# A change to a kernel

A Trainium2 kernel in raw Bass. Each change is traced through the code before it is run; then its result is given, and at the end why.

## The inputs

From the reference program:

~~~python
D_MODEL = 1024
BATCH = 1
SEQ = 1024
DEPTH = 1
DEC_BATCH = 8
DEC_SEQ = 4
PAST_LEN = 512
PAGE_SIZE = 128
H_M = 4
DK_M = 128
DV_M = 128
W_M = H_M * DV_M
H_F = 8
DH_F = 64
W_F = H_F * DH_F
D_FF = -(-8 * D_MODEL // (3 * 256)) * 256
PLE_DIM = 256
CHUNK = 128
Q_BLOCK = 128
EPS = 1e-6
F_SCALE = DH_F ** -0.5
K_SCALE_M = DK_M ** -0.5
SPLIT_SIZES = (W_M, W_M, W_M, W_M, H_M, H_M, W_F, W_F, W_F, H_F, D_MODEL, D_MODEL)
D_IN = sum(SPLIT_SIZES)
kernel_name = 'mlstm_fox_gated_hybrid_step'
_drawn_inputs = setup_inputs
def setup_inputs(seed: int = 0) -> dict:
    key = jax.random.key(seed)
    ks = iter(jax.random.split(key, 48))
    f32 = jnp.float32
    def nrm(shape, scale):
        return jax.random.normal(next(ks), shape, f32) * scale
    n_pages = PAST_LEN // PAGE_SIZE
    n_used = DEC_BATCH * n_pages
    n_pool = n_used + n_used // 4
    page_table = jax.random.permutation(next(ks), n_pool)[:n_used].reshape(DEC_BATCH, n_pages).astype(jnp.int32)
    return {
        'x_prompt': nrm((BATCH, SEQ, D_MODEL), 1.0),
        'x_sample': nrm((DEC_BATCH, DEC_SEQ, D_MODEL), 1.0),
        'p_prompt': nrm((DEPTH, BATCH, SEQ, PLE_DIM), 1.0),
        'p_sample': nrm((DEPTH, DEC_BATCH, DEC_SEQ, PLE_DIM), 1.0),
        'cache_k': nrm((DEPTH, n_pool, PAGE_SIZE, H_F, DH_F), 1.0),
        'cache_v': nrm((DEPTH, n_pool, PAGE_SIZE, H_F, DH_F), 1.0),
        'cache_logf': jax.nn.log_sigmoid(2.5 + nrm((DEPTH, n_pool, PAGE_SIZE, H_F), 1.0)),
        'state_C': nrm((DEPTH, DEC_BATCH, H_M, DK_M, DV_M), 0.1),
        'state_n': nrm((DEPTH, DEC_BATCH, H_M, DK_M), 0.1),
        'state_m': nrm((DEPTH, DEC_BATCH, H_M), 1.0),
        'page_table': page_table,
        'g_mix': 1.0 + nrm((DEPTH, D_MODEL), 0.02),
        'w_in': nrm((DEPTH, D_MODEL, D_IN), D_MODEL ** -0.5),
        'b_mi': nrm((DEPTH, H_M), 0.1),
        'b_mf': jnp.linspace(3.0, 6.0, H_M, dtype=f32)[None, :] + nrm((DEPTH, H_M), 0.1),
        'b_ff': jnp.linspace(1.0, 4.0, H_F, dtype=f32)[None, :] + nrm((DEPTH, H_F), 0.1),
        'g_mh': 1.0 + nrm((DEPTH, H_M, DV_M), 0.02),
        'g_qn': 1.0 + nrm((DEPTH, DH_F), 0.02),
        'g_kn': 1.0 + nrm((DEPTH, DH_F), 0.02),
        'w_pa': nrm((DEPTH, W_M, D_MODEL), W_M ** -0.5),
        'w_pb': nrm((DEPTH, W_F, D_MODEL), W_F ** -0.5),
        'w_out': nrm((DEPTH, D_MODEL, D_MODEL), D_MODEL ** -0.5),
        'g_ffn': 1.0 + nrm((DEPTH, D_MODEL), 0.02),
        'w_gu': nrm((DEPTH, D_MODEL, 2 * D_FF), D_MODEL ** -0.5),
        'w_down': nrm((DEPTH, D_FF, D_MODEL), D_FF ** -0.5),
        'g_ple': 1.0 + nrm((DEPTH, D_MODEL), 0.02),
        'w_ple_gate': nrm((DEPTH, D_MODEL, D_MODEL), D_MODEL ** -0.5),
        'w_ple_proj': nrm((DEPTH, PLE_DIM, D_MODEL), PLE_DIM ** -0.5),
    }
def setup_inputs(seed=0):
    import zlib
    import numpy as np
    out = dict(_drawn_inputs(seed))
    spreads = {}
    factors = {'g_mh': 8.0, 'g_qn': 8.0, 'g_kn': 2.798, 'g_ffn': 4.319, 'g_ple': 8.0}
    for name, (base, spread) in spreads.items():
        noise = np.random.default_rng([zlib.crc32(name.encode()), seed]).standard_normal(out[name].shape)
        drawn = base * np.exp(spread * noise) if base else spread * noise
        out[name] = jnp.asarray(drawn.astype(out[name].dtype))
    for name, factor in factors.items():
        out[name] = (out[name] * factor).astype(out[name].dtype)
    return out
~~~

## The kernel

This version passes the check below. Parts that the changes do not touch are left out, as marked.

~~~python
from contextlib import ExitStack
import concourse.bass as bass
from concourse import mybir
F32 = mybir.dt.float32
F32R = mybir.dt.float32r
BF16 = mybir.dt.bfloat16
I32 = mybir.dt.int32
ALU = mybir.AluOpType
ACT = mybir.ActivationFunctionType
AX = mybir.AxisListType
P = 128
D = 1024
KC = D // P
SEQ = 1024
# ... lines 15 to 20 left out
HM, DM = 4, 128
HF, DH = 8, 64
W = 512
NCH = SEQ // P
# ... lines 25 to 35 left out
def program(nc, a, o):
    ctx = ExitStack()
    with ctx:
# ... lines 39 to 123 left out
        k_in = take("k_in", [P, NCH + 1, DM])
        v_in = take("v_in", [P, NCH + 1, DM])
# ... lines 126 to 198 left out
        raw, wha, wla, gs, after = [], [], [], [], []
# ... lines 200 to 237 left out
        for f, where in enumerate((t_base, t_base + 2 * FSZ, t_base + 4 * FSZ, t_base + 6 * FSZ, t1_at, late, late + 2 * FSZ)):
# ... lines 239 to 270 left out
        for j, (where, h_where) in enumerate(((t3x_at, wf_end), (t1_at, t1_at + 3 * D * 4), (late, late + 3 * D * 4))):
# ... lines 272 to 329 left out
        dve_own = sem("dve_own")
# ... lines 331 to 371 left out
        kv_in = sem("kv_in")
# ... lines 373 to 388 left out
        den_mm = sem("den_mm")
# ... lines 390 to 458 left out
        t_done = again("t_done")
        t_hi = again("t_hi")
        t_lo = again("t_lo")
        o_mm = again("o_mm")
# ... lines 463 to 467 left out
        t_lo2 = again("t_lo2")
# ... lines 469 to 524 left out
        spare = again("spare")
# ... lines 526 to 530 left out
        def plane(q):
            return o["zA"][q * T:(q + 1) * T, :] if q < 2 else o["v_all"]
# ... lines 533 to 596 left out
        def _(sp):
# ... lines 598 to 606 left out
            def store_unit(u):
# ... lines 608 to 610 left out
                sp.dma_start(plane(u // XTILES)[i * P:i * P + rows, :], stage[0:rows, u % 3]).then_inc(unit_st[u % 3], 16)
# ... lines 612 to 615 left out
                load_x(t, 0)
                load_x(t, 1)
            load_group(1)
            for u in range(XTILES):
                store_unit(u)
            load_group(2)
            for u in range(XTILES, 2 * XTILES):
                store_unit(u)
            sp.wait_ge(rows_done, 1)
            RS = o["rows"]
            sp.dma_start(RS[0:HM, :], lfm[:]).then_inc(rows_out, 16)
            sp.dma_start(RS[HM:2 * HM, :], igm[:]).then_inc(rows_out, 16)
            sp.dma_start(RS[2 * HM:3 * HM, :], mlf[:]).then_inc(rows_out, 16)
            sp.dma_start(RS[3 * HM:3 * HM + HF, :], gt[64:64 + HF, :]).then_inc(rows_out, 16)
            sp.dma_start(o["m_prompt"][0].rearrange("b h -> h b"), m_row[:, SEQ - 1:SEQ], allow_slow_non_contiguous=True).then_inc(misc_out, 16)
            sp.dma_start(o["m_sample"][0].rearrange("b h -> h b"), m_row[:, SEQ + DS - 1::DS], allow_slow_non_contiguous=True).then_inc(misc_out, 16)
            sp.wait_ge(col_done, 1)
            sp.dma_start(o["logf_prompt"][0, 0].rearrange("(c p) h -> p c h", p=P), col[:, 0:NCH, 64:64 + HF], allow_slow_non_contiguous=True).then_inc(misc_out, 16)
            sp.dma_start(o["logf_sample"][0].rearrange("b s h -> (b s) h"), col[0:NS, NCH, 64:64 + HF]).then_inc(misc_out, 16)
            sp.wait_ge(rows_out, 64)
            sp.wait_ge(misc_out, 64)
            def load_chunk(n, src):
                j = slot_of(n) if n < 4 + 3 * HM else n % 2
                before = n - 3 if n < 4 + 3 * HM else 13 + n - 16 if n < 18 else n - 2
                if before >= 0:
                    sp.wait_ge(f_lo, before + 1)
                sp.dma_start(fraw[j][:], w_v[:, :, src:src + P]).then_inc(fw_in[j], 16)
            for n in range(3):
                load_chunk(n, n * P)
            for u in range(2 * XTILES, 3 * XTILES):
                store_unit(u)
            load_chunk(3, 3 * P)
            for i in range(3):
                sp.wait_ge(unit_st[i], 16 * XTILES)
            end_phase(sp)
# ... lines 651 to 660 stand in the diff
                    sp.wait_ge(qs_done, g)
                sp.wait_ge(f_st[slot_of(g)], 16 if g < 3 else 32)
                sp.dma_start(qT[:], o["zT"][(M_Q + g) * P:(M_Q + g + 1) * P, :]).then_inc(q_in, 16)
            def load_rows(g):
                if g:
                    sp.wait_ge(head_done, g)
                for r, buf in enumerate((rB, aB, nmB)):
                    sp.dma_start(buf[:], o["rows"][g + r * HM:g + r * HM + 1, :].partition_broadcast(P).rearrange("p a t -> p (a t)")).then_inc(rows_in, 16)
                sp.dma_start(cst[:], a["state_C"][0][:, g:g + 1].rearrange("b a d e -> d (b a) e")).then_inc(cs_in, 16)
            def load_chunks2(g):
                for j, src in enumerate((OFF_FQ + g * P, OFF_FQ + W + g * P, OFF_MO + g * P)):
                    load_chunk(4 + 3 * g + j, src)
            def store_fox(g):
                sp.wait_ge(n2_done, 2 * g + 1)
                sp.dma_start(o["zT"][(FOX_Q + g) * P:(FOX_Q + g + 1) * P, :], fout[0][:]).then_inc(f_st[0], 16)
                sp.wait_ge(n2_done, 2 * g + 2)
                sp.dma_start(o["kT"][g * P:(g + 1) * P, :], fout[1][:]).then_inc(f_st[1], 16)
            load_rows(0)
            load_kv(0)
            sp.dma_start(nst_in[:], a["state_n"][0].rearrange("b h d -> (b h) d")).then_inc(nst_ld, 16)
            load_q(0)
            load_chunks2(0)
            for g in range(1, HM):
                load_chunks2(g)
                load_q(g)
                load_kv(g)
                load_rows(g)
                store_fox(g - 1)
            def load_chunk3(n):
                load_chunk(n, OFF_GA + (n - FIRST) * P)
            def load_qk(g):
                if g:
                    sp.wait_ge(qk_lo, 2 * g)
                rows = slice(g * DH, (g + 1) * DH)
                for src, buf in ((o["zT"][FOX_Q * P:(FOX_Q + 4) * P, :], qd), (o["kT"], kd)):
                    for half in range(2):
                        sp.dma_start(buf[half * DH:(half + 1) * DH, :], src[rows, 0:SEQ]).then_inc(qk3_in, 16)
            def load_v(g):
                if g:
                    sp.wait_ge(v_in3, g)
                sp.dma_start(v3[:], plane(2)[0:SEQ, g * DH:(g + 1) * DH].rearrange("(i p) d -> p i d", p=P)).then_inc(v3_in, 16)
# ... lines 702 to 708 left out
            def load_pages(g, first, last):
                for n in range(first, last):
                    at_p = g * GB * PAGES + n
                    page = sp.value_load(ptb[0:1, at_p:at_p + 1], min_val=0, max_val=NPOOL - 1)
                    sp.dma_start(kvg[:, n // PAGES, n % PAGES, :], a["cache_kv"][bass.ds(page, 1)].rearrange("a p n -> p (a n)")).then_inc(kvg_in[g], 16)
# ... lines 714 to 748 left out
            sp.wait_ge(tp_mm, NCH * HF)
            load_pages(0, 14, 16)
            store_y(HF - 1)
            sp.wait_ge(misc_out, 96)
            end_phase(sp)
            begin_phase(sp, 4)
            sp.dma_start(qT4[:], o["zT"][FOX_Q * P:(FOX_Q + 4) * P, SEQ:T].rearrange("(c p) t -> p c t", p=P)).then_inc(s4_in, 16)
            sp.dma_start(kT4[:], o["kT"][:, SEQ:T].rearrange("(c p) t -> p c t", p=P)).then_inc(s4_in, 16)
            sp.dma_start(v4[:], o["v_all"][SEQ:T, :]).then_inc(s4_in, 16)
            for n in range(FILL_END[1] + 3, FIRST + CHUNKS):
                load_chunk3(n)
            sp.wait_ge(cleared, 1)
            sp.sem_inc(started, 1)
            sp.dma_start(gv[:], a["gains"]).then_inc(gv_in, 16)
            sp.wait_ge(y_st, 16 * HF)
            sp.dma_start(yst5[:, :, 0:SEQ], o["yT"].rearrange("(c p) t -> p c t", p=P)[:, :, 0:SEQ]).then_inc(y5_in, 16)
            sp.wait_ge(o4_mm, 1)
            load_pages(1, 0, GB * PAGES)
            def load_piece(n, j, src, k):
                sp.wait_ge(w_split, n + 1)
                sp.dma_start(raw[j][:].rearrange("p (k n) -> p k n", k=k), src).then_inc(w_ld[j], 16)
            def chunked(name):
                return a[name][0].rearrange("(k p) n -> p k n", p=P)
            def load_gates(slot, row):
                sp.dma_start(gs[slot][:], o["zT"][bass.ds(row, P), :] if not isinstance(row, int) else o["zT"][row:row + P, :]).then_inc(g5_in[slot], 16)
            for n in range(2):
                sp.wait_ge(f_lo, FIRST + CHUNKS - 1 + n)
                load_piece(n, n, chunked("w_pb")[:, :, n * 256:(n + 1) * 256], 4)
            sp.wait_ge(f_st[0], 16 * (5 + CHUNKS // 2))
            load_gates(0, 12 * P)
            sp.wait_ge(o4_mm, 2)
            sp.dma_start(hst5[:], o["hT"].rearrange("(c p) t -> p c t", p=P)).then_inc(h5_in, 16)
            sp.dma_start(mo5[:], o["zT"][0:W, :].rearrange("(c p) t -> p c t", p=P)).then_inc(mo5_in, 16)
            sp.wait_ge(f_st[1], 16 * (5 + CHUNKS // 2))
            load_gates(1, 13 * P)
            for c in range(2, KC):
# ... lines 785 to 790 stand in the diff
                    sp.wait_ge(y5_lo, NT)
                if c >= 4:
# ... lines 793 to 807 stand in the diff
            def load_hidden(n):
                for j in range(2):
                    cols = slice(j * FF + n * P, j * FF + (n + 1) * P)
                    sp.dma_start(rawG[:] if n == 0 and j == 0 else rawA[n % 2][:, j], chunked("w_gu")[:, :, cols]).then_inc(ra_ld[n % 2], 16)
            def store_hidden(n):
                sp.wait_ge(h1_done, 2 * n + 2)
                sp.wait_ge(h2_done, 2 * n + 2)
                rows = o["hf"][n * P:(n + 1) * P, :].rearrange("p (t h i) -> p h t i", t=NT, h=2)
                for h in range(2):
                    sp.dma_start(rows[:, h], thirds(hst[n % 2][:, h])).then_inc(hf_st[n % 2], 16)
            for c in range(KC):
                load_piece(8 + c, c % 2, chunked("w_out")[:, :, c * P:(c + 1) * P], KC)
                if c == 1:
                    sp.wait_ge(a_mm, 36)
                    sp.dma_start(pin[:], a["pT"].rearrange("(k p) t -> p k t", p=P)).then_inc(p_in, 16)
                    sp.dma_start(pjr[:], chunked("w_ple_proj")).then_inc(pj_in, 16)
                    sp.wait_ge(t_done, 30)
                    load_hidden(0)
                if c >= 4:
                    store_x(c - 4)
            for c in range(4, KC):
                store_x(c)
            for u in range(NT * KC):
                c, t = u // NT, u % NT
                projected(sp, u)
                sp.dma_start(o["pjT"][c * P:(c + 1) * P, cut(t)], pjs[:, u % 3, :]).then_inc(pj_st[u % 3], 16)
            sp.wait_ge(t2_done, 4)
            sp.wait_ge(xf_lo[3], 4)
            load_hidden(1)
            for n in range(2, PAIRS):
                sp.wait_ge(wf_lo, 7 * (n - 1))
                load_hidden(n)
                store_hidden(n - 2)
            def load_down(n):
                t, k, j = n // NFF, n % NFF, n % 3
                if n == 0:
# ... lines 844 to 853 left out
            def load_gate7(j):
# ... lines 855 to 858 left out
                sp.dma_start(gwr[j % 2][:].rearrange("p (k n) -> p k n", k=KC), chunked("w_ple_gate")[:, :, j * P:(j + 1) * P]).then_inc(gw_in[j % 2], 16)
# ... lines 860 to 900 left out
        def _(pool):
# ... lines 902 to 967 left out
            def load_forget(b):
                for i in range(PAGES):
                    page = pool.value_load(ptb[0:1, b * PAGES + i:b * PAGES + i + 1], min_val=0, max_val=NPOOL - 1)
                    pool.dma_start(lfT[b * HF:(b + 1) * HF, i * PAGE:(i + 1) * PAGE],
                                   a["cache_lfT"][bass.ds(page, 1)].rearrange("a h s -> (a h) s")).then_inc(lfp_in, 16)
# ... lines 973 to 999 left out
            for s, n in ((w_split, 2), (b_done, 6), (a_mm, 12), (t_done, 6), (o_mm, 6), (x5_done, 3), (t_lo2, 1), (sum5, 3)):
                pool.sem_inc(s, n)
            pool.sem_inc(cleared, 1)
# ... lines 1003 to 1005 left out
            def split_piece(n, count, j, hi, lo):
                pool.wait_ge(w_ld[j], count * 16)
                pool.sem_inc(spare, 1)
# ... lines 1009 to 1011 left out
            def low_t2(c):
                pool.wait_ge(t_hi, 3 * c + 3)
                nc.gpsimd.tensor_tensor(tl[:, c, cut(2)], tmp[:, 2, :], th[:, c, cut(2)].bitcast(F32), ALU.subtract).then_inc(t_lo2, 1)
# ... lines 1015 to 1028 left out
            pool.wait_ge(t_lo, 2 * KC)
            pool.wait_ge(t_lo2, KC + 1)
# ... lines 1031 to 1038 left out
            for c in range(KC - 2):
                for t in range(NT):
                    add_squares(NT * c + t)
                pool.wait_ge(o_mm, NT * c + 9)
# ... lines 1043 to 1100 left out
        def _(act):
# ... lines 1102 to 1162 left out
            for j, (lo, n, name) in enumerate(((0, HM, "b_mi"), (32, HM, "b_mf"), (64, HF, "b_ff"))):
# ... lines 1164 to 1166 left out
            for half in range(2):
                for j, name in enumerate(("g_qn", "g_kn")):
# ... lines 1169 to 1200 left out
            def gate_store(n, row):
                j = slot_of(n)
                act.wait_ge(f_out, 3 * n + 3)
                act.dma_start(o["zT"][row * P:(row + 1) * P, :], fout[j][:]).then_inc(f_st[j], 16)
# ... lines 1205 to 1212 left out
            for g in range(HM):
                c0 = 4 + 3 * g
# ... lines 1215 to 1223 left out
                gate_high(c0 + 1)
                gate_out(c0, 0)
                gate_out(c0, 1)
                gate_high(c0 + 2)
                gate_out(c0, 2)
                mean_out(g, 0)
                gate_out(c0 + 1, 0)
                mean_out(g, 1)
                act.wait_ge(den_mm, g + 1)
                nc.scalar.activation(dd[:, SEQ:], pS[:, NS:2 * NS], ACT.Abs)
                nc.scalar.activation(dd[:, 0:SEQ], pB[:], ACT.Abs).then_inc(abs_done, 1)
                gate_out(c0 + 1, 1)
# ... lines 1236 to 1239 left out
                gate_out(c0 + 1, 2)
                mean_out(g, 3)
                gate_high(c0 + 3)
                gate_out(c0 + 2, 0)
                mean_out(g, 4)
                gate_out(c0 + 2, 1)
# ... lines 1246 to 1251 left out
                gate_out(c0 + 2, 2)
                gate_store(c0 + 2, g)
# ... lines 1254 to 1320 left out
                act.wait_ge(o4_mm, g + 1)
                act.wait_ge(rc4, g + 1)
                if g:
                    act.wait_ge(ot4_mm, g)
                nc.scalar.activation(o4s[:], BANK[2 + g][:], ACT.Identity, scale=mx4[:, g, 3:4]).then_inc(o4_out, 1)
            for f in range(UNITS4):
                gate_out3(IN3 // 2 + f)
                if f in (3, 12):
                    exp4(f // 12)
                if f in (5, 14):
                    scale4(f // 14)
            act.wait_ge(cleared, 1)
            act.sem_inc(started, 1)
            act.wait_ge(y5_in, 16)
            act.wait_ge(y4_done, 2)
            for t in range(NT):
                nc.scalar.copy(acth[:, 4:8, cut(t)], yst5[:, :, cut(t)]).then_inc(y5_hi, 1)
            def sigmoid5(c):
                act.wait_ge(g5_in[c % 2], 16 * (c // 2) + 16)
                nc.scalar.activation(gs[c % 2][:], gs[c % 2][:], ACT.Sigmoid).then_inc(g5_sig, 1)
            sigmoid5(0)
            sigmoid5(1)
            act.wait_ge(mo5_in, 16)
            for h in range(HM):
                nc.scalar.activation(mo5[:, h, :], mo5[:, h, :], ACT.Sigmoid).then_inc(mo_sig, 1)
            for n in range(HM * NT):
                h, t = n // NT, n % NT
                act.wait_ge(hss_mm, n + 1)
                nc.scalar.activation(rvm[:, h, t * TW:(t + 1) * TW], BANK[4 + n % 4][:, 0:TW], ACT.Ln, scale=1.0 / DM, bias=epsc[:]).then_inc(hln, 1)
            sigmoid5(2)
            sigmoid5(3)
            for h in range(HM):
                act.wait_ge(hln, NT * h + NT)
                nc.scalar.activation(rvm[:, h, :], rvm[:, h, :], ACT.Exp, scale=-0.5).then_inc(hrv, 1)
            sigmoid5(4)
# ... lines 1356 to 1363 stand in the diff
                    nc.scalar.activation(gs[c % 2][:], gs[c % 2][:], ACT.Sigmoid).then_inc(g5_sig, 1)
                    for t in range(NT):
                        act.wait_ge(t_done, g * 12 + 3 * c + t + 1 + 6)
                        act.sem_inc(spare, 1)
                        nc.scalar.copy(th[:, bass.ds(g * 4 + c, 1), t * TW:(t + 1) * TW].rearrange("p a t -> p (a t)"), tmp[:, t, :]).then_inc(t_hi, 1)
            def high_weight(n, f):
                act.wait_ge(ra_ld[n % 2], 32 * (n // 2 + 1))
                if f in (1, 3, 4):
                    act.wait_ge(ws_done, 4 * n + 3)
                if f == 6:
                    act.wait_ge(ws_done, 4 * n + 4)
                if n:
                    act.wait_ge(p_mm, 14 * (n - 1) + 2 * f + 2)
                nc.scalar.copy(wfh[:, f].rearrange("p (k n) -> p k n", k=4), weight_form(n, f)).then_inc(wf_hi, 1)
            for c in range(KC):
                if c == 1:
                    act.wait_ge(p_in, 16)
                    for k in range(2):
                        nc.scalar.copy(pTh[:, k, :], pin[:, k, :]).then_inc(pt7_hi, 1)
                if c == 2:
                    act.wait_ge(pj_in, 16)
                    for k in range(2):
                        nc.scalar.copy(pjh[:, k, :], pjr[:, k, :]).then_inc(pj_hi, 1)
                if c == 4:
                    act.wait_ge(pt7_lo, 2)
                    act.wait_ge(pj_lo, 2)
                for f in {4: (0, 1, 2), 5: (3, 4), 6: (5, 6)}.get(c, ()):
                    high_weight(0, f)
                for t in range(NT):
                    act.wait_ge(x5_done, 3 * c + t + 4)
                    act.wait_ge(sum5, 3 * c + t + 1)
                    nc.scalar.activation(sqt[:, t, :], XR[:, c, cut(t)], ACT.Square).then_inc(sq5, 1)
            for t in range(NT):
                act.wait_ge(ss5_mm, t + 1)
                nc.scalar.activation(rv[t][:], BANK[4 + t][:, 0:TW], ACT.Ln, scale=1.0 / D, bias=epsc[:]).then_inc(act_own, 1)
# ... lines 1399 to 1496 left out
        def _(dve):
# ... lines 1498 to 1573 left out
            for g in range(HM):
# ... lines 1575 to 1581 left out
                dve.wait_ge(kv_in, 64 * g + 64)
                nc.vector.scalar_tensor_tensor(out=kws[:], in0=k_in[0:NS, NCH:NCH + 1, :].to_broadcast([NS, DB, DM]), scalar=DM ** -0.5,
                                               in1=rB[0:NS, SEQ + DS - 1::DS].unsqueeze(2).to_broadcast([NS, DB, DM]),
                                               op0=ALU.mult, op1=ALU.mult)
                nc.vector.scalar_tensor_tensor(out=kw[:], in0=k_in[:, 0:NCH, :], scalar=DM ** -0.5,
# ... lines 1587 to 1676 left out
                for j in range(2):
                    ins = nc.vector.tensor_copy(qz[j * DH:(j + 1) * DH, c, :, 2 * c + j, :], qT4[j * DH:(j + 1) * DH, c, :].rearrange("p (b t) -> p b t", t=DS))
            ins.then_inc(qz_done, 1)
            for g in range(2):
                dve.wait_ge(l4_mm, g + 1)
                own.step(nc.vector.tensor_reduce(mx4[:, g, 0:1], lg4[:, 0:n + NS], AX.X, ALU.max))
                nc.vector.tensor_scalar(mx4[:, g, 1:2], mx4[:, g, 0:1], -1.0, None, ALU.mult).then_inc(nb4, 1)
                dve.wait_ge(e4_done, g + 1)
                nc.vector.reciprocal(mx4[:, g, 3:4], mx4[:, g, 2:3]).then_inc(rc4, 1)
                dve.wait_ge(tp4_mm, g + 1)
                if g:
                    dve.wait_ge(o4_mm, g)
                nc.vector.tensor_copy(pT4[0:NS, PAGES, :], pB[0:NS, 512:512 + P])
                nc.vector.tensor_copy(pT4[:, 0:PAGES, :].rearrange("p a b -> p (a b)"), pB[:, 0:512]).then_inc(pt4_done, 1)
                dve.wait_ge(ot4_mm, g + 1)
                out_v = lg4[:, 0:W].rearrange("p (c b h t) -> p c b h t", c=4, b=GB, h=HF)
                for c in range(4):
                    for j in range(2):
                        ins = nc.vector.tensor_copy(yst5[j * DH:(j + 1) * DH, c, SEQ + g * GB * DS:SEQ + (g + 1) * GB * DS].rearrange("p (b t) -> p b t", t=DS),
                                                    out_v[j * DH:(j + 1) * DH, c, :, 2 * c + j, :])
                ins.then_inc(y4_done, 1)
            dve.wait_ge(cleared, 1)
            dve.sem_inc(started, 1)
            for t in range(NT):
                dve.wait_ge(y5_hi, t + 1)
                nc.vector.tensor_tensor(actl[:, 4:8, cut(t)], yst5[:, :, cut(t)], acth[:, 4:8, cut(t)].bitcast(F32), ALU.subtract).then_inc(y5_lo, 1)
            def norm_mlstm(h):
                dve.wait_ge(hrv, h + 1)
                own.step(nc.vector.scalar_tensor_tensor(out=rvm[:, h, :], in0=hst5[:, h, :], scalar=gv[:, h:h + 1], in1=rvm[:, h, :],
                                                        op0=ALU.mult, op1=ALU.mult))
                nc.vector.tensor_tensor(rvm[:, h, :], rvm[:, h, :], mo5[:, h, :], ALU.mult).then_inc(hm_done, 1)
            def low_mlstm(h):
                dve.wait_ge(hm_hi, h + 1)
                nc.vector.tensor_tensor(actl[:, h, :], rvm[:, h, :], acth[:, h, :].bitcast(F32), ALU.subtract).then_inc(hm_lo, 1)
            dve.wait_ge(gv_in, 16)
# ... lines 1712 to 1726 stand in the diff
                    return
                dve.wait_ge(t_hi, g * 12 + u + 1)
                at_c = (slice(None), bass.ds(g * 4 + c, 1), slice(t * TW, (t + 1) * TW))
                nc.vector.tensor_tensor(tl[at_c].rearrange("p a t -> p (a t)"), tmp[:, t, :],
                                        th[at_c].rearrange("p a t -> p (a t)").bitcast(F32), ALU.subtract).then_inc(t_lo, 1)
            with dve.Fori(0, 2) as g:
                own.enter(g, 12)
                for u in range(12):
                    c, t = u // 3, u % 3
                    if t == 0:
                        dve.wait_ge(g5_sig, g * 4 + c + 1 + KC)
                    dve.wait_ge(a_mm, g * 12 + u + 1 + 12)
                    if t == 2:
                        dve.wait_ge(t_lo2, g * 4 + c + 1)
                        dve.sem_inc(spare, 1)
                    own.step(nc.vector.tensor_tensor(tmp[:, t, :], BANK[u % 4][:, 0:TW], gs[c % 2][:, t * TW:(t + 1) * TW], ALU.mult))
                    nc.vector.tensor_tensor(tmp[:, t, :], tmp[:, t, :], tpart[:, bass.ds(g * 4 + c, 1), t * TW:(t + 1) * TW].rearrange("p a t -> p (a t)"),
                                            ALU.add).then_inc(t_done, 1)
                    if u > 0:
                        low_t(g, u - 1)
                low_t(g, 11)
                own.leave(2)
            dve.wait_ge(xr_in, 64)
            def low_weights(forms):
                for f in forms:
                    dve.wait_ge(wf_hi, f + 1)
                    nc.vector.tensor_tensor(wfl[:, f].rearrange("p (k n) -> p k n", k=4), weight_form(0, f),
                                            wfh[:, f].rearrange("p (k n) -> p k n", k=4).bitcast(F32), ALU.subtract).then_inc(wf_lo, 1)
                    if f == 2:
                        dve.wait_ge(wf_lo, 3)
                        nc.vector.tensor_tensor(blocks_of(0)[1], blocks_of(0)[1], weight_form(0, 1), ALU.subtract).then_inc(ws_done, 1)
            for c in range(KC):
                if c == 2:
                    for k in range(2):
                        dve.wait_ge(pt7_hi, k + 1)
# ... lines 1762 to 1773 left out
                low_weights({5: (0, 1, 2), 6: (3, 4), 7: (5, 6)}.get(c, ()))
                for t in range(NT):
                    u = 3 * c + t
                    dve.wait_ge(o_mm, u + 7)
# ... lines 1778 to 1910 left out
        def _(pe):
# ... lines 1912 to 1966 left out
            def gate_unit(n, t, half=None):
                j, u = slot_of(n) if n < 4 + 3 * HM else n % 2, 3 * n + t
                if half != 1:
                    if t == 0:
                        pe.wait_ge(f_lo, n + 1)
                    if u < 2:
                        pe.wait_ge(unit_out, 3 * XTILES)
                    else:
                        pe.wait_ge(f_out, u - 1)
                m = 0 if half != 1 else 3 * KC // 2
                for k in range(KC) if half is None else range(half * KC // 2, (half + 1) * KC // 2):
                    for w, x in ((fwh, acth), (fwh, actl), (fwl, acth)):
                        ins = nc.tensor.matmul(BANK[u % 2][:, 0:TW], w[j][:, k, :], x[:, k, cut(t)], start=m == 0, stop=m == 3 * KC - 1)
                        m += 1
                if half != 0:
                    ins.then_inc(f_mm, 1)
            def mean_unit(g, s):
                pe.wait_ge(f_out, 3 * (4 + 3 * g) + s + 1)
                if g or s:
                    pe.wait_ge(n2_ln, 6 * g + s)
                else:
                    pe.wait_ge(gcur_done, 1)
                nc.tensor.matmul(pQ[:, 0:TW], blk[:], sqn[:, s // 3, cut(s % 3)], start=True, stop=True).then_inc(n2_mm, 1)
            for n in range(4):
                for t in range(NT):
                    gate_unit(n, t)
# ... lines 1993 to 1995 left out
            for g in range(HM):
                c0 = 4 + 3 * g
                pe.wait_ge(kv_in, 64 * g + 64)
                if g:
                    pe.wait_ge(head_done, g)
                for i in range(NCH):
                    nc.tensor.transpose(pB[:, i * P:(i + 1) * P], k_in[:, i, :], ident[:])
                nc.tensor.transpose(pS[:, NS:2 * NS], k_in[0:NS, NCH, :], ident[0:NS, 0:NS]).then_inc(tk_mm, 1)
                gate_unit(c0, 0)
                gate_unit(c0, 1)
                pe.wait_ge(kt_done, g + 1)
                pe.wait_ge(qs_done, g + 1)
                for c in range(NCH):
                    nc.tensor.matmul(pA[:, c * P:(c + 1) * P], kT[:, c * P:(c + 1) * P], qT[:, c * P:(c + 1) * P], start=True, stop=True)
                nc.tensor.matmul(pS[0:NS, 0:NS], kT[:, SEQ:], qT[:, SEQ:], start=True, stop=True).then_inc(s_mm, 1)
                pe.wait_ge(kw_done, g + 1)
                for c in range(NCH):
                    nc.tensor.matmul(pB[:, c * P:(c + 1) * P], kw[:, c, :], v_in[:, c, :], start=True, stop=True)
                pe.wait_ge(sws_done, g + 1)
                for c in range(NCH):
                    ins = nc.tensor.matmul(pS[:, 2 * NS + c:2 * NS + c + 1], kw[:, c, :], ones[:, 0:1], start=True, stop=True)
                ins.then_inc(u_mm, 1)
                gate_unit(c0, 2)
                mean_unit(g, 0)
                gate_unit(c0 + 1, 0)
                mean_unit(g, 1)
                pe.wait_ge(sw_done, g + 1)
                pe.wait_ge(c_done, g + 1)
                for c in range(NCH):
                    t = slice(c * P, (c + 1) * P)
                    nc.tensor.matmul(pA[:, t], v_in[:, c, :], sw[:, t], start=True, stop=c == 0)
                    if c > 0:
                        nc.tensor.matmul(pA[:, t], states[:, c - 1, :], qs[:, t], start=False, stop=True)
                nc.tensor.matmul(pB[:, 0:P], ones[:], sw[:, 0:P], start=True, stop=True)
                nc.tensor.matmul(pB[:, P:512], ones[:], dn[:, P:512], start=True, stop=True)
                nc.tensor.matmul(pB[:, 512:], ones[:], dn[:, 512:], start=True, stop=True)
                pe.wait_ge(cs_in, 16 * g + 16)
                nc.tensor.matmul(pS[:, 0:NS], v_in[0:NS, NCH, :], sw[0:NS, SEQ:], start=True, stop=False)
                for b in range(DB):
                    nc.tensor.matmul(pS[:, b * DS:(b + 1) * DS], cst[:, b, :], qs[:, SEQ + b * DS:SEQ + (b + 1) * DS],
                                     start=False, stop=b == DB - 1)
                nc.tensor.matmul(pS[:, NS:2 * NS], ones[0:NS, :], sw[0:NS, SEQ:], start=True, stop=False)
                nc.tensor.matmul(pS[:, NS:2 * NS], ones[:], nqs[:], start=False, stop=True).then_inc(den_mm, 1)
                gate_unit(c0 + 1, 1)
# ... lines 2040 to 2051 stand in the diff
            pe.wait_ge(head_done, HM)
            pe.wait_ge(n2_ln, 6 * HM)
            nc.tensor.transpose(pQ[0:HM * (DB + 1), 0:P], nout[:], ident[:]).then_inc(n_mm, 1)
            end_phase(pe)
            def logits3(g, i):
                if i == 0:
                    pe.wait_ge(qk_lo, 2 * g + 2)
                free = 8 * g if i < 2 else 8 * g + i - 1 if i < 4 else 8 * g + i
                if free:
                    pe.wait_ge(nb_done, free)
                out = lg_bank(i)
                q = qst[:, g % 2, i * P:(i + 1) * P]
                n = (i + 1) * P
                for c in range(0, n, 512):
                    w = min(512, n - c)
                    last = c + w == n
                    nc.tensor.matmul(out[:, c:c + w], q, khh[:, g % 2, c:c + w], start=True, stop=False)
                    ins = nc.tensor.matmul(out[:, c:c + w], q, klo[:, g % 2, c:c + w], start=False, stop=not last)
                    if last:
                        ins = nc.tensor.matmul(out[:, n - P:n], identb[:], maskb[:], start=False, stop=True)
                ins.then_inc(lg_mm, 1)
            def turn_p3(g, i):
                pe.wait_ge(p_done, 8 * g + i + 1)
                free = 8 * g if i < 2 else 8 * g + i - 1 if i < 4 else 8 * g + i
                if free:
                    pe.wait_ge(pt_out, free)
                for j in range(i + 1):
                    ins = nc.tensor.transpose(tp_bank(i)[:, j, :], lg[:, i % 2, j * P:(j + 1) * P], ident[:])
                ins.then_inc(tp_mm, 1)
            def values3(g, m):
                pe.wait_ge(pt_out, 8 * g + 2 * m + 2)
                if m == 0:
                    pe.wait_ge(v_in3, g + 1)
                    if g:
                        pe.wait_ge(y_done, 2 * g - 1)
                if m == 2 and g:
# ... lines 2088 to 2095 left out
            def fill(done, count):
                for h in range(done, done + count):
                    gate_unit(FIRST + h // 6, h // 2 % 3, h % 2)
# ... lines 2099 to 2143 left out
            def values4(g):
                pe.wait_ge(pt4_done, g + 1)
                nc.tensor.matmul(BANK[2 + g][:], pT4[0:NS, PAGES, :], v4[:], start=True, stop=False)
                for i in range(PAGES):
                    for b in range(GB):
                        rows = slice(b * NS, (b + 1) * NS)
                        ins = nc.tensor.matmul(BANK[2 + g][rows, :], pT4[:, i, rows], kvg[:, b, i, W:], start=False, stop=i == PAGES - 1)
                ins.then_inc(o4_mm, 1)
            def turn_out4(g):
                pe.wait_ge(o4_out, g + 1)
                for c in range(4):
                    ins = nc.tensor.transpose(lg4[:, c * P:(c + 1) * P], o4s[:, c * P:(c + 1) * P], ident[:])
                ins.then_inc(ot4_mm, 1)
            for f in range(UNITS4):
                if f == 4:
                    pe.wait_ge(consts, 5)
                    pe.wait_ge(y_done, 2 * HF)
                    pe.wait_ge(qz_done, 1)
                    pe.wait_ge(grp_done, 1)
                    logits4(0)
                if f == 5:
                    turn_p4(0)
                if f == 6:
                    values4(0)
                if f == 7:
                    turn_out4(0)
                if f == 13:
                    pe.wait_ge(y4_done, 1)
                    logits4(1)
                if f == 14:
                    turn_p4(1)
                if f == 15:
                    values4(1)
                if f == 16:
                    turn_out4(1)
# ... lines 2179 to 2187 stand in the diff
                return ins
            def act_tile(first, t):
                return [lambda k, b=b: b[:, first + k, t * TW:(t + 1) * TW] for b in (acth, actl)]
            def halves(slot, half):
                return [lambda k, b=b: b[slot][:, k * 256 + half * P:k * 256 + (half + 1) * P] for b in (wha, wla)]
            def chunks8(pair, slot):
                return [lambda k, b=b: b[slot][:, k * P:(k + 1) * P] for b in pair]
            for c in range(KC):
                if c % 2 == 0:
                    pe.wait_ge(w_split, c // 2 + 3)
                for t in range(NT):
                    u = 3 * c + t
                    if c == 0:
                        pe.wait_ge(y5_lo, t + 1)
                    if u >= 4:
                        pe.wait_ge(b_done, u + 3)
                    product(BANK[u % 4][:, 0:TW], halves(c // 2 % 2, c % 2), act_tile(4, t), range(4)).then_inc(b_mm, 1)
                if c == 1:
                    for n in range(HM * NT):
                        h, t = n // NT, n % NT
                        pe.wait_ge(hsq, h + 1)
                        if n >= 4:
# ... lines 2210 to 2215 stand in the diff
                    c, t = u // 3, u % 3
                    if u % 6 == 0:
                        pe.wait_ge(w_split, g * 2 + 4 + c // 2 + 3)
                    pe.wait_ge(t_done, g * 12 + u + 3)
                    product(BANK[u % 4][:, 0:TW], halves(c // 2, c % 2), act_tile(0, t), range(4)).then_inc(a_mm, 1)
# ... lines 2221 to 2234 stand in the diff
                    nc.tensor.matmul(BANK[4 + t][:, 0:TW], ones[:], rv[t][:], start=True, stop=True).then_inc(ss5_mm, 1)
            pe.wait_ge(pt7_lo, 2)
            pe.wait_ge(pj_lo, 2)
            for u in range(NT * KC):
                c, t = u // NT, u % NT
                if u in (2, 3):
                    pe.wait_ge(x5_done, 3 * KC + u - 2 + 1)
                if u >= 4:
                    projected(pe, u - 4)
                product(bank_proj(u), [lambda k, b=b: b[:, k, c * P:(c + 1) * P] for b in (pjh, pjl)],
                        [lambda k, b=b: b[:, k, cut(t)] for b in (pTh, pTl)], range(2)).then_inc(pj_mm, 1)
                if u == 2:
                    sums5()
            def form_product(n, f, s):
                q = 2 * f + s
                if n == 0 and q < 8:
                    if q < 4:
                        projected(pe, NT * KC - (2, 1, 4, 4)[q])
                    if q == 4:
                        pe.wait_ge(rv_done, NT)
                    if q == 7:
                        projected(pe, NT * KC - 3)
                elif q < 8:
                    pe.wait_ge(ev_done, event(n - 1, ("v7", "w", "u1", "g2")[f], s))
                elif q < 10:
                    pe.wait_ge(s1_done, 2 * n + s + 1)
                else:
                    pe.wait_ge(ev_done, event(n, ("v6", "c11")[f - 5], s))
                w, x = (wfh, wfl), (xfh, xfl)
                out = bank_p(n, f, s)
                for k in range(4):
                    if n == 0 and s == 0:
                        pe.wait_ge(xf_lo[f], k + 1)
                    for i, j in ((0, 0), (0, 1), (1, 0)):
                        ins = nc.tensor.matmul(out, w[i][:, f, k * P:(k + 1) * P], x[j][f][:, k, sub(s)],
# ... lines 2270 to 2294 left out
            def gates7(t):
# ... lines 2296 to 2298 left out
                for c in range(KC):
# ... lines 2300 to 2308 left out
                    product(bank_gate(v), [lambda k, b=b: b[:, c, k * P:(k + 1) * P] for b in (gwh, gwl)],
# ... lines 2310 to 2331 left out
    both = _np.concatenate([laid["x_prompt"].reshape(SEQ, D), laid["x_sample"].reshape(NS, D)], 0)
# ... lines 2333 to 2354 left out
~~~

## The check

Each version is built for the chip and then run in the instruction-level simulator with its race detector on. The run must end, and the outputs must be finite and agree with the reference within bounds. A version can fail by a data race, a semaphore race, a deadlock, NaN or inf, wrong values, a read of memory that it has not written, or a refusal by the build. The simulator fills memory that was never written with NaN and refuses most reads of bytes that still belong to an earlier tile.

## Change 1, to the kernel above

~~~diff
--- before.py
+++ after.py
@@ -651,10 +651,13 @@
             def load_kv(g):
                 c = slice(g * DM, (g + 1) * DM)
                 if g:
+                    sp.wait_ge(den_mm, g)
+                for q, buf in enumerate((k_in, v_in)):
+                    sp.dma_start(buf[:, 0:NCH, :], plane(q)[0:SEQ, c].rearrange("(i p) d -> p i d", p=P)).then_inc(kv_in, 16)
+                if g:
                     sp.wait_ge(us_mm, g)
                 for q, buf in enumerate((k_in, v_in)):
                     sp.dma_start(buf[0:NS, NCH, :], plane(q)[SEQ:T, c]).then_inc(kv_in, 16)
-                    sp.dma_start(buf[:, 0:NCH, :], plane(q)[0:SEQ, c].rearrange("(i p) d -> p i d", p=P)).then_inc(kv_in, 16)
             def load_q(g):
                 if g:
                     sp.wait_ge(s_mm, g)
@@ -785,6 +788,8 @@
                 if c % 2 == 0 and c < 6:
                     n = c // 2 + 1
                     load_piece(n, n % 2, chunked("w_pb")[:, :, n * 256:(n + 1) * 256], 4)
+                if c >= 6:
+                    load_piece(c - 2, c % 2, chunked("w_pa")[:, :, (c - 6) * 256:(c - 5) * 256], 4)
                 sp.wait_ge(b_done, 3 * c + 3)
                 load_gates(c % 2, (12 + c) * P)
                 if c == 4:
@@ -793,15 +798,14 @@
                     k = 2 * (c - 4)
                     sp.dma_start(XR[:, k:k + 2, :], a["xT"].rearrange("(k p) t -> p k t", p=P)[:, k:k + 2, :]).then_inc(xr_in, 16)
             sp.wait_ge(b_done, 6 + 3 * KC - 3)
-            with sp.Fori(0, 2) as g:
-                for j in range(2):
-                    c = sp.snap(g * 512 + j * 256)
-                    load_piece(g * 2 + 4 + j, j, chunked("w_pa")[:, :, bass.ds(c, 256)], 4)
-                    for i in range(2):
-                        row = sp.snap(g * 512 + (4 + 2 * j + i) * P)
+            for n in range(4):
+                if n >= 2:
+                    load_piece(n + 4, n % 2, chunked("w_pa")[:, :, n * 256:(n + 1) * 256], 4)
+                for i in range(2):
+                    if n == 0:
                         sp.wait_ge(b_done, 6 + 3 * KC - 3 + 3 * i)
-                        sp.wait_ge(t_done, g * 12 + 6 * j + 3 * i + 3)
-                        load_gates(i, row)
+                    sp.wait_ge(t_done, 6 * n + 3 * i + 3)
+                    load_gates(i, (4 + 2 * n + i) * P)
             def store_x(c):
                 sp.wait_ge(x5_done, 3 * c + 6)
                 sp.dma_start(o["xS"][c * P:(c + 1) * P, :], XR[:, c, :]).then_inc(xs_st, 16)
@@ -1356,8 +1360,8 @@
             for h in range(HM):
                 act.wait_ge(hm_done, h + 1)
                 nc.scalar.copy(acth[:, h, :], rvm[:, h, :]).then_inc(hm_hi, 1)
-                if h < 3:
-                    sigmoid5(5 + h)
+                if h != 1:
+                    sigmoid5((5, 0, 6, 7)[h])
             with act.Fori(0, 2) as g:
                 for c in range(4):
                     act.wait_ge(g5_in[c % 2], g * 32 + 16 * (c // 2) + 80)
@@ -1712,15 +1716,14 @@
             for c in range(KC):
                 if 3 <= c < 7:
                     norm_mlstm(c - 3)
-                if c >= 5:
-                    low_mlstm(c - 5)
+                for h in {5: (0,), 6: (1, 2), 7: (3,)}.get(c, ()):
+                    low_mlstm(h)
                 dve.wait_ge(g5_sig, c + 1)
                 for t in range(NT):
                     u = 3 * c + t
                     dve.wait_ge(b_mm, u + 1)
                     nc.vector.tensor_tensor(tpart[:, c, t * TW:(t + 1) * TW], BANK[u % 4][:, 0:TW], gs[c % 2][:, t * TW:(t + 1) * TW],
                                             ALU.mult).then_inc(b_done, 1)
-            low_mlstm(3)
             def low_t(g, u):
                 c, t = u // 3, u % 3
                 if t == 2:
@@ -2040,12 +2043,12 @@
                 mean_unit(g, 2)
                 gate_unit(c0 + 1, 2)
                 mean_unit(g, 3)
+                gate_unit(c0 + 2, 0)
+                mean_unit(g, 4)
                 pe.wait_ge(h_done, g + 1)
                 for b in range(DB):
                     nc.tensor.matmul(pA[:, b * DM:(b + 1) * DM], kws[:, b, :], v_in[0:NS, NCH, :], start=True, stop=True)
                 nc.tensor.matmul(pB[:, 0:DB], k_in[0:NS, NCH, :], rB[0:NS, SEQ + DS - 1::DS], start=True, stop=True).then_inc(us_mm, 1)
-                gate_unit(c0 + 2, 0)
-                mean_unit(g, 4)
                 gate_unit(c0 + 2, 1)
                 mean_unit(g, 5)
                 gate_unit(c0 + 2, 2)
@@ -2179,9 +2182,11 @@
                 fill(IN3 + 2 * f, 2)
             pe.wait_ge(cleared, 1)
             pe.sem_inc(started, 1)
-            def product(out, w, x, k_range, start=True, stop=True):
+            def product(out, w, x, k_range, ready=None):
                 n, total = 0, 3 * len(k_range)
                 for k in k_range:
+                    if ready:
+                        ready(k)
                     for i, j in ((0, 0), (0, 1), (1, 0)):
                         ins = nc.tensor.matmul(out, w[i](k), x[j](k), start=n == 0, stop=n == total - 1)
                         n += 1
@@ -2210,6 +2215,16 @@
                             pe.wait_ge(hln, n - 3)
                         nc.tensor.matmul(BANK[4 + n % 4][:, 0:TW], ones[:], rvm[:, h, t * TW:(t + 1) * TW], start=True, stop=True).then_inc(hss_mm, 1)
             pe.wait_ge(b_done, 6 + 3 * KC)
+            def merged_ready(t):
+                def ready(k):
+                    if k in (0, KC - 1):
+                        c = KC - 2 if k == 0 else k
+                        if k == 0:
+                            pe.wait_ge(t_done, 6 + 3 * KC - 3 + t)
+                            pe.sem_inc(spare, 1)
+                        pe.wait_ge(t_lo if t < 2 else t_lo2, 2 * c + t + 1 if t < 2 else c + 2)
+                        pe.sem_inc(spare, 1)
+                return ready
             pe.wait_ge(hm_lo, HM)
             with pe.Fori(0, 2) as g:
                 for u in range(12):
@@ -2221,14 +2236,11 @@
             with pe.Fori(0, KC // 2) as g:
                 for u in range(6):
                     j, t = u // 3, u % 3
-                    if j == 0:
-                        pe.wait_ge(t_lo if t < 2 else t_lo2, 2 * KC - 1 + t if t < 2 else KC + 1)
-                        pe.sem_inc(spare, 1)
                     if t == 0:
                         pe.wait_ge(w_split, g * 2 + 8 + j + 3)
                     pe.wait_ge(x5_done, g * 6 + u + 1)
                     product(BANK[u % 3][:, 0:TW], chunks8((wha, wla), j), [lambda k, b=b: b[:, k, t * TW:(t + 1) * TW] for b in (th, tl)],
-                            range(KC)).then_inc(o_mm, 1)
+                            range(KC), merged_ready(t) if j == 0 else None).then_inc(o_mm, 1)
             def sums5():
                 pe.wait_ge(sum5, 3 * KC + 3)
                 for t in range(NT):
~~~

### Trace

**Step 1. Hunks in order.**
- `load_kv`: the 0:NCH loads of `k_in`/`v_in` now wait on `den_mm` and are issued first. The NCH rows still wait on `us_mm`.
- SP phase 5: `w_pa` pieces 4 and 5 (`raw[0]`, `raw[1]`) are loaded at c = 6, 7. The SP Fori becomes a Python loop over n.
- ACT: `sigmoid5(6)` and `sigmoid5(7)` each move one head later.
- DVE: `low_mlstm` runs 0 at c=5, 1 and 2 at c=6, 3 at c=7.
- PE phase 2: `gate_unit(c0+2,0)` and `mean_unit(g,4)` go before the `h_done` wait.
- PE `product`: `start`/`stop` give way to `ready`.
- PE output product: `merged_ready` waits on `t_done`, `t_lo` and `t_lo2` at k=0 and k=7.

**Step 2. Does `den_mm` cover all readers of the 0:NCH part?** The PE reads it in the transposes, in the `kw`×`v_in` matmuls and in `matmul(pA[:, t], v_in[:, c, :], ...)`, all before the instruction with `.then_inc(den_mm, 1)`. MATMULs complete in program order per the Trainium skill's TensorE page. The DVE reads `k_in[:, 0:NCH]` for `kw`, and the PE waits on `kw_done` before `den_mm`. The later matmuls for `us_mm` read only `[0:NS, NCH, :]`, which is a different column block. That block keeps its `us_mm` wait. The printed accesses are covered.

**Step 3. `kv_in` counts.** There are still four DMAs of 16 per head, and waits ask for 64g+64. The full count needs all four. Head g+1's first increments come after `den_mm`, when the PE and the DVE have both passed head g's wait. No partial sum meets a wait.

**Step 4. Can PE's earlier `gate_unit(c0+2,0)` block `us_mm`?** For g=0, c0=4, n=6, u=18. It waits `f_lo >= 7` and `f_out >= 17`. Chunk 6 is loaded by `load_chunks2(0)`, before any `load_kv(1)`. `f_out` 17 is `gate_out(5,1)`, before ACT's `gate_out(c0+1,2)`. `mean_unit(0,4)` waits `f_out >= 17` and `n2_ln >= 4`, which is `mean_out(g,3)`. Printed ACT lines put that before `gate_out(c0+2,0)`. The last head, g=3, has the same shape with n=15. Whether Pool makes `f_lo` for chunk c0+2 only after a wait on `us_mm`, or ACT waits on it in lines 1236 to 1239, is left out. The printed lines show no cycle.

**Step 5. Piece numbering.** `w_split` starts at 2, so `load_piece(4)` waiting for 5 means piece 2 is split, and piece 5 waiting for 6 means piece 3 is split. `raw[0]` and `raw[1]` are free at those points. Columns are (c-6)*256 = 0 and 256. n=2 loads piece 6 at column 512 after `w_split` 7, and n=3 loads piece 7 at 768. Each piece is loaded once, and `w_ld[j]` rises in the old order.

**Step 6. Gates.** The row was g*512+(4+2j+i)*P and is (4+2n+i)*P with n=2g+j, hence equal. For n=0, i=0: `b_done` 27, with offset 6, is 21 units, so c=6 has used slot 0. For i=1, 30 frees slot 1. For n=1, i=0, `t_done` 9 is three new units. For n=3, i=1, it is 24. All equal the old formula.

**Step 7. Is the destination of the split still protected?** The old SP waited `b_done` 27 before piece 4 and reached 30 before piece 5, so the loads themselves trailed the readers of `wha[0]` (c = 4, 5), and `wha[1]` (c = 6, 7). Now piece 4 may arrive while PE is at c=4 (only `b_done` 18, 12 units, was waited on). Pool must then wait on `b_mm` itself before overwriting `wha[0]`. Pieces 2 and 3 already arrive while pieces 0 and 1 are being multiplied, so such a wait must exist for them. For pieces 4 and 5 the lines 1009 to 1028 are left out. The `a_mm` offset of 12 would make an `a_mm` wait trivial for them. This remains an open risk rather than a shown fault.

**Step 8. Cycle between ACT and DVE?** ACT: hi0, sig5, hi1, hi2, sig6, hi3, sig7. The tuple gives 5, 6, 7 at h=0, 2, 3. DVE at c=5 does norm2, low0 (hi0), then needs `g5_sig` 6, sig5. At c=6: norm3, low1, low2 (hi1, hi2 need norm1 and norm2), then sig6. At c=7: low3 needs hi3, which needs sig6 and norm3, both earlier. Then sig7 follows hi3. Gate 6 needs `b_done` 21 and gate 7 needs 24, units through c=4 and c=5. SP's added wait at c=7 is for piece 3's split, which PE needs at c=6 anyway. No cycle.

**Step 9. `merged_ready` bank reuse.** Output u=0,1,2 uses banks 0,1,2. The last users in the gated product are local u = 8, 9, 10 of g=1, global 20, 21, 22, giving `t_done` 27, 28, 29. The wait is 6+24-3+t = 27+t. `t_done` comes with the add after the multiply that reads the bank. Exact. Units 3 to 5 wait for `x5_done`.

**Step 10. Operands.** k=0 covers c=0..6: `t_lo` 13 for t=0, 14 for t=1, matching 2c+t+1 with c=6. `t_lo2` has offset 1, so c=6 gives 8 = c+2. k=7 asks 15, 16 and 9, the old final values. `low_t` follows `t_hi`, so `th` is ready also. Writers at c=7 touch other columns. DVE and Pool finish these without needing `o_mm` in the printed lines: Pool's first shown `o_mm` wait follows its full `t_lo` waits.

**Step 11. `product` signature.** No printed caller passes `start` or `stop`, and `ready` is called immediately, so the closure over t is sound. The chain still has start at n=0 and stop at the end. A wait inside an accumulation chain leaves the bits alone.

**Step 12. Weighing.** No printed line fails. The riskiest change is the early load of pieces 4 and 5: SP no longer delays them behind the B products, so Pool's own unseen wait must hold. A race there would be the first fault. Next is a hang if Pool orders `us_mm` before `f_lo` of chunk c0+2. For the output product, `t_done` 27+t and `t_lo` 2c+t+1 close the new reads. The forecast is a pass with those reservations.

Verdict before the run: it passes the check (chance of passing: 68 in 100).

### Result

The version passed the check. It also gave the right result on a Trainium2 chip.

## Why change 1 passed

A near version failed with a data race:

~~~text
PsumBankConflict: PSUM bank conflict (core 0): PE WRITE(bank0) and the earlier DVE READ(bank0) both use PSUM bank 0, partitions 0-31, and nothing orders them: the earlier instruction is DVE instruction #676 and engine PE is only synchronized with DVE instructions through #675.
Prior Instruction I-7588 : DVE TensorTensor out=[dt.float32@tmp_174_set+704:[[1056, 128], [1, 352]]] in=[dt.float32@bank0_set:[[512, 128], [1, 352]], dt.float32@gs0_163_set+704:[[1056, 128], [1, 352]]] op=AluOpType.mult  update:S[dve_own]++1
[cut]
~~~

From that version to this one:

~~~diff
--- before.py
+++ after.py
@@ -2220,4 +2220,7 @@
                     if k in (0, KC - 1):
                         c = KC - 2 if k == 0 else k
+                        if k == 0:
+                            pe.wait_ge(t_done, 6 + 3 * KC - 3 + t)
+                            pe.sem_inc(spare, 1)
                         pe.wait_ge(t_lo if t < 2 else t_lo2, 2 * c + t + 1 if t < 2 else c + 2)
                         pe.sem_inc(spare, 1)
~~~

The easiest place to break is the first write of the output product. The old wait, `t_lo` 15 for t=0, implied that DVE was past every use of bank 0. `merged_ready` lowers it at k=0 to 2·6+0+1 = 13. DVE reaches 13 in `low_t(g, 6)`, after unit 7's add and before unit 8's multiply of `BANK[u % 4]`, which is `BANK[0]`.

The near version lacked `pe.wait_ge(t_done, 6 + 3 * KC - 3 + t)`. Its message names that pair: a PE write to bank0 against a DVE multiply reading bank0 into `tmp` at +704 with `gs0`. 704 is 2·352, so t=2, c=2, u=8, likely of g=1. PE was synchronized only through #675, one instruction short.

PE's own last gated product waits for `t_done` 26, which also ends at unit 7. The added wait is 27 for t=0, and unit 8's add raises that count after the multiply; 28 and 29 cover units 9 and 10 on banks 1 and 2. The PSUM page gives the rule: two engines on one bank and quadrant at once collide, so a semaphore must order them. At k=7 the waits are 15, 16 and 9, the old final values, so the operands are ready too.

The trace in hindsight. The forecast was right. Step 9 decided it: last users at local units 8, 9 and 10, `t_done` 27, 28 and 29, exactly the hazard of the near version. Step 12 is inexact where it says `t_done` 27+t and `t_lo` "close the new reads": `t_done` is needed for the early bank write, and `t_lo` and `t_lo2` close the operand reads. It also ranked the early `w_pa` loads as the riskiest change, while the near run broke at the bank write. The other counts recompute correctly. Step 7 inferred Pool's guard on `wha` from the earlier pieces, since its lines are left out, and step 4 rested on unseen ACT and Pool lines; the result settles both doubts for the checked run, and the right chip result agrees.

To carry over. When a wait on a product's input is relaxed so that the product starts earlier, check whether that wait also ordered the last reader of the PSUM bank it writes, and count whether the new value still reaches that reader.
